# A change to a kernel

A Trainium2 kernel in raw Bass. Each change is traced through the code before it is run; then its result is given, and at the end why.

## The inputs

From the reference program:

~~~python
D_MODEL = 1024
BATCH = 1
SEQ = 128
DEPTH = 2
DEC_BATCH = 1
DEC_SEQ = 256
PAST_LEN = 128
GRID_W = 64
N_MIXERS = 2
N_LAYERS_A = (DEPTH + 1) // 2
N_LAYERS_B = DEPTH // 2
HD_A = 64
H_A = D_MODEL // (2 * HD_A)
H_B = 16
HD_B = D_MODEL // H_B
NA_KH = 8
NA_KW = 16
ROPE_BASE = 10000.0
N_GROUPS = 4
EXP_PER_GROUP = 8
N_EXPERTS = N_GROUPS * EXP_PER_GROUP
TOP_K = 2
D_EXPERT = 512
MOE_BLOCK = 128
Q_BLOCK = 128
LN_EPS = 1e-5
DEEPNORM_ALPHA = (2.0 * DEPTH) ** 0.25
DEEPNORM_BETA = (8.0 * DEPTH) ** -0.25
kernel_name = 'hybrid_diffattn_natten_hmoe_prefix_step'
_drawn_inputs = setup_inputs
def setup_inputs(seed: int = 0) -> dict:
    key = jax.random.key(seed)
    ks = jax.random.split(key, 26)
    f32 = jnp.float32
    D = D_MODEL
    def nrm(k, shape, scale):
        return jax.random.normal(k, shape, f32) * scale
    return {
        'x_prompt': nrm(ks[0], (BATCH, SEQ, D), 1.0),
        'x_sample': nrm(ks[1], (DEC_BATCH, DEC_SEQ, D), 1.0),
        'cache_a_k': nrm(ks[2], (DEC_BATCH, N_LAYERS_A, PAST_LEN, 2 * H_A, HD_A), 1.0),
        'cache_a_v': nrm(ks[3], (DEC_BATCH, N_LAYERS_A, PAST_LEN, H_A, 2 * HD_A), 1.0),
        'cache_b_k': nrm(ks[4], (DEC_BATCH, N_LAYERS_B, PAST_LEN, H_B, HD_B), 1.0),
        'cache_b_v': nrm(ks[5], (DEC_BATCH, N_LAYERS_B, PAST_LEN, H_B, HD_B), 1.0),
        'c': nrm(ks[6], (DEC_BATCH, D), 1.0),
        'c_ctx': nrm(ks[7], (D,), 1.0),
        'w_ada': nrm(ks[8], (DEPTH, D, 6 * D), 0.5 * D ** -0.5),
        'b_ada': nrm(ks[9], (DEPTH, 6 * D), 0.02),
        'ln_g': 1.0 + nrm(ks[10], (DEPTH, 2, D), 0.02),
        'ln_b': nrm(ks[11], (DEPTH, 2, D), 0.02),
        'w_qkv_a': nrm(ks[12], (N_LAYERS_A, D, 3 * D), D ** -0.5),
        'lam_a': nrm(ks[13], (N_LAYERS_A, 4, HD_A), 0.1),
        'subln_a': 1.0 + nrm(ks[14], (N_LAYERS_A, 2 * HD_A), 0.02),
        'w_o_a': nrm(ks[15], (N_LAYERS_A, D, D), DEEPNORM_BETA * D ** -0.5),
        'w_qkv_b': nrm(ks[16], (N_LAYERS_B, D, 3 * D), D ** -0.5),
        'rpb_b': nrm(ks[17], (N_LAYERS_B, H_B, 2 * NA_KH - 1, 2 * NA_KW - 1), 0.02),
        'w_o_b': nrm(ks[18], (N_LAYERS_B, D, D), DEEPNORM_BETA * D ** -0.5),
        'w_rg': nrm(ks[19], (DEPTH, D, N_GROUPS), D ** -0.5),
        'b_rg': nrm(ks[20], (DEPTH, N_GROUPS), 0.01),
        'w_re': nrm(ks[21], (DEPTH, D, N_EXPERTS), D ** -0.5),
        'b_re': nrm(ks[22], (DEPTH, N_EXPERTS), 0.01),
        'w_gate': nrm(ks[23], (DEPTH, N_EXPERTS, D, D_EXPERT), D ** -0.5),
        'w_up': nrm(ks[24], (DEPTH, N_EXPERTS, D, D_EXPERT), D ** -0.5),
        'w_down': nrm(ks[25], (DEPTH, N_EXPERTS, D_EXPERT, D), DEEPNORM_BETA * D_EXPERT ** -0.5),
    }
def setup_inputs(seed=0):
    import zlib
    import numpy as np
    out = dict(_drawn_inputs(seed))
    spreads = {}
    factors = {'cache_b_k': 6.238,
     'cache_b_v': 5.197,
     'lam_a': 8.0,
     'subln_a': 31.501,
     'rpb_b': 200.0,
     'b_rg': 54.463,
     'b_re': 64.0}
    for name, (base, spread) in spreads.items():
        noise = np.random.default_rng([zlib.crc32(name.encode()), seed]).standard_normal(out[name].shape)
        drawn = base * np.exp(spread * noise) if base else spread * noise
        out[name] = jnp.asarray(drawn.astype(out[name].dtype))
    for name, factor in factors.items():
        out[name] = (out[name] * factor).astype(out[name].dtype)
    return out
~~~

## The kernel

This version passes the check below. Parts that the changes do not touch are left out, as marked.

~~~python
from contextlib import ExitStack
import math
import numpy as np
import concourse.bass as bass
from concourse import mybir
P = 128
D = 1024
KD = D // P
NT = 3
LAYERS = 2
HEADS = 16
HD = 64
# ... lines 13 to 20 left out
G = 4
BLK = P // G
FW = DE // G
W = 2 * FW
WD = D // G
NB = (NT * P * TOPK + NE * (BLK - 1)) // BLK
NBX = NB + 2
RING = 6
BASE = (RING, 0, 2 * RING)
# ... lines 30 to 50 left out
NTHR = NT * P // BLK
N_CUM = NE + BUFS
C_ID, C_POS, C_TRI, C_ONE, C_IOTA, C_TOK, C_ROPE, C_WIN, C_BASE, C_LOW, C_THR, C_SPARE, C_SKIP, C_PIECE, C_SEL, C_PAR, C_ZERO = np.cumsum(
# ... lines 54 to 62 left out
def constants():
# ... lines 64 to 66 left out
    c[:, C_POS:C_POS + P] = p[None, :] % BLK
# ... lines 68 to 82 left out
    c[:, C_THR:C_THR + NTHR] = BLK * np.arange(NTHR)[None, :]
# ... lines 84 to 86 left out
    c[:, C_SPARE] = TOPK * NT * P + 1 + p % BLK
    c[:, C_SKIP] = 2.0 * NT * P * (p % BLK)
    c[:, C_PIECE] = p // BLK
    for j in range(G):
        c[j, C_SEL + j * BLK:C_SEL + j * BLK + 2] = 1.0
    return c
def backbone_kernel(nc, x_prompt, x_sample, cache_a_k, cache_a_v, cache_b_k, cache_b_v, c, c_ctx,
# ... lines 94 to 97 left out
    with ctx:
        def sb(name, shape, dt=F32):
            return ctx.enter_context(nc.sbuf_tensor(name, shape, dt))
# ... lines 101 to 103 left out
        def sem(name):
            return ctx.enter_context(nc.semaphore(name))
        def sem2(name):
            return [sem(f"{name}_{l}") for l in range(LAYERS)]
        cst = sb("cst", [P, C_ZERO])
        x = sb("x", [P, NT, D])
        modb = sb("modb", [P, 4, D])
        wr = sb("wr", [P, LAYERS, KD, NG + NE])
        br = sb("br", [P, LAYERS, NG + NE])
        condr = sb("condr", [P, 2, KD])
        cond = sb("cond", [P, KD, BLK])
        modT = sb("modT", [P, 2, 2, KD])
        lnc = sb("lnc", [P, 2, KD])
        nmr = sb("nmr", [P, NT])
        lamb = sb("lamb", [P, 4 * HD])
        lam = sb("lam", [P, 4])
        negm = sb("negm", [P, 2, 2])
        most = sb("most", [P, 4])
        sums = sb("sums", [P, 2, 2, PAIRS])
        sqs = sb("sqs", [P, 2, 4])
        hvar = sb("hvar", [P, 4])
        hrs = sb("hrs", [P, 2, 4])
        htmp = sb("htmp", [P, 4])
        hpol = sb("hpol", [P, 4])
        subc = sb("subc", [P, KD])
        rsum = sb("rsum", [P, 2 * HEADS])
        st = sb("st", [P, 4, 6])
        mv = sb("mv", [P, NT, 2])
        var = sb("var", [P, 8])
        newt = sb("newt", [P, 8])
        rstd = sb("rstd", [P, 8])
        gatew = sb("gatew", [P, 2, NT])
        sloti = sb("sloti", [P, 2 * NT], I32)
        tokf = sb("tokf", [P, NBX + 8])
        gatef = sb("gatef", [P, NBX + 8])
# ... lines 139 to 144 stand in the diff
        qkv, hT, qT, kT, kctx, vctx, o = overlay([
            ("qkv", [P, NT, 3 * D], F32), ("hT", [P, KD, NT * P], F32), ("qT", [P, KD, NT * P], F32),
            ("kT", [P, KD, 4 * P], F32), ("kctx", [P, D], F32), ("vctx", [P, D], F32), ("o", [P, NT, D], F32)])
        sb("large_region", [P, 2 * RING * CH])
        rope, t1 = overlay([("rope", [P, 4, 512], F32), ("t1", [P, D], F32)])
        (btab,) = overlay([("btab", [P, HEADS * BM * GRID_W], F32)])
        yo, xg, place, tokens, xs, gt, _, mst, mbias, sg, hp, hm = overlay([
            ("yo", [P, 2, WD], F32), ("xg", [P, LANES, WD], F32),
            ("place", [P, NT * P], F32), ("tokens", [P, NT * P], F32), ("xs", [P, KD, BLK], F32), ("gt", [P, 2, WD], F32),
            ("small_gap", [P, 3136 - ((LANES + 4) * WD + KD * BLK + 2 * NT * P)], F32), ("mst", [P, 2, 512], F32),
            ("mbias", [G, 2, 512], F32), ("sg", [P, FW], F32), ("hp", [P, FW], F32), ("hm", [P, G, BLK], F32)])
        sb("small_region", [P, 6144])
        hTf = hT[:, :, :].rearrange("p k n -> p (k n)")
        prob = [hTf[:, 768 * i:768 * (i + 1)].rearrange("p (h n) -> p h n", h=2) for i in range(2)]
# ... lines 159 to 164 stand in the diff
        def tile_ps(t):
            return ps_t[:, 1024 * t:1024 * (t + 1)]
        def acc_at(j, t):
            return (j, t * WD) if t < 2 else (4 + j // 2, j % 2 * WD)
        def acc_tile(t):
            if t < 2:
                return ps[:, 0:G, t * WD:(t + 1) * WD]
            return ps[:, G:G + 2, :].rearrange("p b (j w) -> p (b j) w", w=WD)
        ident = cst[:, C_ID:C_ID + P]
        ones = cst[:, C_ONE:C_ONE + P]
        tri = cst[:, C_TRI:C_TRI + P]
        mdram = nc.dram_tensor("mdram", (LAYERS, 2, 6 * D), F32).ap()
        xmod = nc.dram_tensor("xmod", (NT * P, D), F32).ap()
        bpad = nc.dram_tensor("bpad", (2, HEADS * BM, BREP, P), F32).ap()
        ld_small = sem("ld_small")
        ld_x, ld_wr, cond_zero, lnc_ld = sem("ld_x"), sem("ld_wr"), sem("cond_zero"), sem("lnc_ld")
        st_land = [sem(f"st_land{i}") for i in range(RING)]
# ... lines 182 to 188 stand in the diff
        lam_rdy = sem("lam_rdy")
        pad_done, x2_done = sem("pad_done"), sem("x2_done")
        gt_ld, x2_added = sem("gt_ld"), sem("x2_added")
        bias_ld = sem("bias_ld")
        ld_cond = sem("ld_cond")
        out_done = sem("out_done")
        ctx_ld = sem2("ctx_ld")
        h_rdy, hT_ps, hT_rdy = sem2("h_rdy"), sem2("hT_ps"), sem2("hT_rdy")
        qkv_done, qkv_ev = sem2("qkv_done"), sem2("qkv_ev")
        wo_done = sem2("wo_done")
        roped = sem("roped")
        qk_ps, qT_ev, kT_ev = sem2("qk_ps"), sem2("qT_ev"), sem2("kT_ev")
# ... lines 201 to 204 left out
        rt_pe, rt_dve, rt_act = sem2("rt_pe"), sem2("rt_dve"), sem("rt_act")
        tab_rdy, tok_rdy, rt_free = sem("tab_rdy"), sem("tok_rdy"), sem("rt_free")
        lg_rdy, sel_rdy, key_rdy, key_ps = sem("lg_rdy"), sem("sel_rdy"), sem("key_rdy"), sem("key_ps")
        moe_land = [[sem(f"moe_land{l}_{i}") for i in range(RING)] for l in range(LAYERS)]
        gu_used, dn_used = sem2("gu_used"), sem2("dn_used")
        idx_rdy = sem2("idx_rdy")
        gath = [[sem(f"gath{l}_{i}") for i in range(LANES)] for l in range(LAYERS)]
        xs_rdy, sg_rdy, hm_rdy = sem2("xs_rdy"), sem2("sg_rdy"), sem2("hm_rdy")
        yo_rdy, y_added, y_third = sem2("yo_rdy"), sem2("y_added"), sem2("y_third")
        pe_steps = sem("pe_steps")
        pool_steps, sp_steps = sem("pool_steps"), sem("sp_steps")
        sq_done, sq_rdy, hn_rdy = sem("sq_done"), sem("sq_rdy"), sem("hn_rdy")
        x_rdy, nmr_rdy = sem2("x_rdy"), sem("nmr_rdy")
        h_last, y_out = sem("h_last"), sem("y_out")
        QKV_A = KD
        WO0 = [QKV_A + 12 + 4 * KD]
        ADA1 = WO0[0] + WO_N
        QKV_B = ADA1 + KD
        WO0.append(QKV_B + 12)
        MOE0 = [QKV_B, WO0[1] + WO_N]
        def qkv_chunk(l, c):
            return QKV_B + c if l else QKV_A + 3 * c + 2 * max(c - 8, 0)
        def ada_chunk(i, k):
# ... lines 228 to 242 stand in the diff
        UNITS = NT * PAIRS
        ADA_BANK = (6, 6, 7, 6, 7, 1)
        def wait_chunk(eng, n):
            eng.wait_ge(st_land[n % RING], 16 * (n // RING + 1))
        def table(eng, col, lo, hi):
            return eng.value_load(tabi[0:1, bass.ds(col, 1)] if not isinstance(col, int) else tabi[0:1, col:col + 1],
                                  min_val=lo, max_val=hi)
        def wait_apart(eng, step, s, value):
            eng.wait_ge(s, value)
            eng.sem_inc(step, 1)
        def taken(l, s, start):
            return (gu_used[l], start * 2 + (s // 2 + 1)) if s < GU else (dn_used[l], start * 2 + (s - GU + 1))
        def read_up(b):
            return b * 2 + 4
        block = ctx.enter_context(nc.Block())
        @block.sync
        def _(sp):
            def load_ada(i, k):
# ... lines 261 to 267 stand in the diff
                    .then_inc(st_land[n % RING], 16)
            for k in range(KD):
                load_ada(0, k)
            for l in range(LAYERS):
                wq = w_qkv[l].rearrange("a (k p) n -> p (a k) n", k=KD)
                for cidx in range(12):
                    n = qkv_chunk(l, cidx)
                    g, ck = cidx // 4, cidx % 4
                    sp.wait_ge(st_free, n + 1)
                    if l and cidx < RING:
                        wait_apart(sp, sp_steps, *taken(0, n % RING, n_all))
                    sp.dma_start(raw[:, n % RING, :].rearrange("p (k n) -> p k n", k=2),
                                 wq[:, 2 * ck:2 * ck + 2, g * D:(g + 1) * D]).then_inc(st_land[n % RING], 16)
# ... lines 281 to 284 left out
                for c in range(WO_N):
                    n = WO0[l] + c
                    sp.wait_ge(st_free, n + 1)
                    sp.dma_start(raw[:, n % RING, :].rearrange("p (k n) -> p k n", k=2),
                                 wo[:, 2 * c:2 * c + 2, :]).then_inc(st_land[n % RING], 16)
# ... lines 290 to 292 left out
                def load(i, e, base, freed):
                    landed = i * 16
                    for s in range(RING):
                        if freed is None:
                            last = MOE0[l] - 1 - (MOE0[l] - 1 - s) % RING if i == 1 else MOE0[l] - 1 - (KD if l == 0 else 0)
                            sp.wait_ge(st_free, RING + last + 1)
# ... lines 299 to 325 left out
                with sp.Fori(BUFS, n_load) as i:
                    load(i, table(sp, T_LIST + i, 0, NE - 1), table(sp, T_BASE + i, 0, 2 * RING),
                         table(sp, T_FREE + i, 0, NB))
                landed = n_load * 16
                for s in range(RING):
                    wait_apart(sp, sp_steps, moe_land[l][s], landed)
                for s in range(RING):
# ... lines 333 to 339 left out
        def _(pool):
# ... lines 341 to 348 left out
            def rows(l, cnd, vec):
                return mdram[l, cnd:cnd + 1, vec * D:(vec + 1) * D].to_broadcast([P, D])
            def load_mod(l, stage):
                for cnd in range(2):
                    for i, vec in enumerate((3 * stage + 1, 3 * stage)):
                        pool.dma_start(modb[:, 2 * cnd + i, :], rows(l, cnd, vec)).then_inc(mod_ld, 16)
            def load_gates(l):
                for cnd in range(2):
                    pool.dma_start(lnb[:, cnd, :], rows(l, cnd, 2)).then_inc(lnb_ld, 16)
            def load_gate_pieces(l):
                for cnd in range(2):
                    for j in range(G):
                        pool.dma_start(gt[j * BLK:(j + 1) * BLK, cnd, :],
                                       mdram[l, cnd:cnd + 1, 5 * D + j * WD:5 * D + (j + 1) * WD].to_broadcast([BLK, WD]))\
# ... lines 363 to 366 left out
            def chain(ins):
                pool.drain()
                return ins
            for l in range(LAYERS):
                ck, cv = ((cache_a_k, cache_a_v), (cache_b_k, cache_b_v))[l]
                if l == 0:
                    pool.wait_ge(st_free, RING + KD)
                pool.dma_start(kctx[:, :], ck[0, 0].rearrange("t h d -> t (h d)")).then_inc(ctx_ld[l], 16)
# ... lines 375 to 377 left out
                    pool.wait_ge(x_rdy[0], NT)
                    pool.wait_ge(mblk_saved[0], 64)
                    pool.wait_ge(mblk_saved[1], 96)
                    for hf in range(2):
                        for qh in range(BREP):
                            src = bass.AP(tensor=bpad.tensor, offset=hf * HEADS * BM * BREP * P + 63 - 8 * qh,
                                          ap=[[P - 1, 8], [BREP * P, HEADS * BM], [1, GRID_W]])
                            q0 = 64 * hf + 8 * qh
                            pool.dma_start(btab[q0:q0 + 8, :].rearrange("p (a n) -> p a n", n=GRID_W), src)                                .then_inc(bias_ld, 16)
                nk, nv = ((new_a_k, new_a_v), (new_b_k, new_b_v))[l]
                pool.wait_ge(qkv_ev[l], 6)
                pool.dma_start(nk[0, 0].rearrange("t h d -> t (h d)"), qkv[:, 0, D:2 * D]).then_inc(out_done, 16)
# ... lines 390 to 395 stand in the diff
                def head_norm(q):
                    t, half = q // 2, q % 2
                    s0, ss, r = sums[:, t % 2, 0, 4 * half:4 * half + 4], sqs[:, half, :], hrs[:, half, :]
                    pool.wait_ge(exp_done[l], 4 * q + 4)
                    chain(pool.tensor_scalar(hvar[:, :], s0, EPS, None, ALU.mult))
                    chain(pool.tensor_tensor(hvar[:, :], hvar[:, :], s0, ALU.mult))
                    pool.wait_ge(sq_rdy, q + 1)
                    if q >= 2:
                        pool.wait_ge(o_ev[l], q - 1)
                    chain(pool.tensor_tensor(hvar[:, :], hvar[:, :], ss, ALU.add))
                    ri = r.bitcast(I32)
                    chain(pool.tensor_scalar(ri, hvar[:, :].bitcast(I32), -0.5, float(0x5F3759DF), ALU.mult, ALU.add))
# ... lines 408 to 429 left out
                load_affine(l, 0, modb)
# ... lines 431 to 433 left out
                def gather(b, lane):
# ... lines 435 to 438 left out
                    pool.indirect_dma_start(out=xg[:, lane, :], out_offset=None,
                                            in_=xmod.rearrange("r (j w) -> (r j) w", j=G),
                                            in_offset=bass.IndirectOffsetOnAxis(ap=at, axis=0),
                                            bounds_check=G * NT * P - 1, oob_is_err=False)\
# ... lines 443 to 453 left out
                load_affine(l, 1, modb)
# ... lines 455 to 469 left out
        def _(act):
            small = 0
            def load(dst, src):
                nonlocal small
# ... lines 474 to 477 left out
            act.dma_start(cst[:, :], consts[:, 0:C_ZERO]).then_inc(ld_x, 16)
# ... lines 479 to 482 left out
            act.activation(cond[:, :, 0:2].rearrange("p k c -> p c k"), condr[:, :, :], ACT.Silu).then_inc(cond_rdy, 1)
# ... lines 484 to 486 left out
            def take_ada(i):
                act.wait_ge(st_free, RING + ada_chunk(i, KD - 1) + 1)
                if i == 2 or i == 5:
                    act.wait_ge(mt_ps, 1 + i // 5)
                if i > 2:
                    act.wait_ge(mblk_saved[i % 2], 32 * ((i - 1) // 2))
                act.activation(mst[:, i % 2, :], ps[:, ADA_BANK[i], :], ACT.Copy).then_inc(mblk_ev, 1)
                if i:
                    act.wait_ge(mblk_ev, i + 1)
                    lo = (i % 3) * CH
                    for c in range(2):
                        act.dma_start(mdram[i // 3, c, lo:lo + CH].rearrange("(j n) -> j n", j=G), mst[c:P:BLK, i % 2, :])\
                            .then_inc(mblk_saved[i % 2], 16)
                if i == 3:
                    for r, w in enumerate((ln_g, ln_b)):
                        act.dma_start(mst[2 + r:2 * BLK:BLK, 1, :], w[0, 1].rearrange("(j n) -> j n", j=2)).then_inc(lnc_ld, 16)
# ... lines 503 to 505 left out
            take_ada(0)
# ... lines 507 to 522 left out
                    act.wait_ge(done, t + 1)
                    act.activation(dst[:, :, t * P:(t + 1) * P], tile_ps(t).rearrange("p (k n) -> p k n", k=KD),
                                   ACT.Copy).then_inc(ready, 1)
            for l in range(LAYERS):
                if l:
                    for t in range(NT):
                        act.wait_ge(hT_ps[l], t + 1)
                        for k in range(KD // 2 if t else KD):
                            take_h(t, k).then_inc(hp_act, 1)
                for g in range(3):
                    for t in range(NT):
                        if t < NT - 1:
                            act.wait_ge(qkv_done[l], 2 * g + t + 1)
# ... lines 536 to 545 stand in the diff
                def exps(u):
                    t = u // PAIRS
                    n = keys[t]
                    e = prob[u % 2]
                    act.wait_ge(negm_rdy[l], u + 1)
                    if u >= 2:
                        act.wait_ge(pT_done[l], u - 1)
                    for h in range(2):
                        ins = act.activation(e[:, h, 0:n], ps[:, 2 * (u % 2) + h, 0:n], ACT.Exp,
                                             bias=negm[:, u % 2, h:h + 1], accum_out=sums[:, t % 2, h, u % PAIRS:u % PAIRS + 1])
                    ins.then_inc(exp_done[l], 1)
                def take_pT(u):
# ... lines 558 to 588 left out
                if l == 0:
                    take_ada(5)
# ... lines 591 to 598 left out
                if l == 0:
                    act.wait_ge(nmr_rdy, 1)
                    for t in range(2):
                        act.activation(x[:, t, :].rearrange("p (j w) -> p j w", j=G), acc_tile(t), ACT.Identity,
                                       bias=nmr[:, t:t + 1], scale=rstd[:, t:t + 1])\
                            .then_inc(h_rdy[1], 1)
        @block.tensor
        def _(pe):
            mm = nc.tensor.matmul
            pe.sem_inc(st_free, RING)
            for l in range(LAYERS):
                pe.sem_inc(gu_used[l], 2)
# ... lines 611 to 629 stand in the diff
                return a[:, k * P:(k + 1) * P]
            def transpose_tiles(src, ready, done, rows=by_stride, tiles=range(NT), least=NT):
                for t in tiles:
                    pe.wait_ge(ready, min(t + 1, least))
                    for k in range(KD):
                        ins = nc.tensor.transpose(tile_ps(t)[:, k * P:(k + 1) * P], rows(src(t), k), ident)
                    ins.then_inc(done, 1)
            def project(lhs, nk, k0, slot, last, tile_done):
                for kk in range(nk):
                    k = k0 + kk
                    for t in range(NT):
                        for hf in range(2):
                            ins = mm(ps[:, 2 * t + hf, :], lhs[:, k, t * P:(t + 1) * P],
                                     raw[:, slot, kk * D + hf * 512:kk * D + (hf + 1) * 512],
# ... lines 644 to 646 left out
                ins.then_inc(st_free, 1)
# ... lines 648 to 658 left out
            pe.wait_ge(mblk_ev, 1)
            turn_mod(0, 7)
            for l in range(LAYERS):
# ... lines 662 to 664 left out
                else:
                    pe.wait_ge(mblk_ev, 6)
                    pe.wait_ge(h_rdy[l], 2)
                    transpose_tiles(lambda t: x[:, t, :], h_rdy[l], hT_ps[l], by_run, range(2))
                    pe.wait_ge(h_last, 1)
                    transpose_tiles(lambda t: x[:, t, :], h_rdy[l], hT_ps[l], by_run, (2,), 2)
                    pe.wait_ge(hp_act, 3 * KD)
                    pe.wait_ge(hp_dve, 2 * KD)
                for g in range(3):
                    if g:
                        pe.wait_ge(qkv_ev[l], 3 * g)
                    for ck in range(4):
                        n = qkv_chunk(l, 4 * g + ck)
# ... lines 678 to 685 stand in the diff
                    pe.wait_ge(roped, 4)
                    pe.wait_ge(mblk_ev, 5)
                pe.wait_ge(qkv_ev[l], 9)
                pe.wait_ge(ctx_ld[l], 32)
                for j in range(PAIRS):
                    bq, bk = 4 + 2 * (j % 2), 5 + 2 * (j % 2)
                    if j >= 2:
                        pe.wait_ge(qT_ev[l], j - 1)
                        pe.wait_ge(kT_ev[l], j - 1)
                    for t in range(NT):
                        ins = nc.tensor.transpose(ps[:, bq, t * P:(t + 1) * P], qkv[:, t, j * P:(j + 1) * P], ident)
                    ins.then_inc(qk_ps[l], 1)
# ... lines 698 to 709 left out
                def scores(u):
# ... lines 711 to 713 left out
                    for h in range(2):
                        ins = mm(ps[:, 2 * (u % 2) + h, 0:keys[t]],
# ... lines 716 to 728 left out
                def attend(u):
# ... lines 730 to 733 left out
                    if l == 0:
                        if u % 4 == 0 and u >= 8:
                            pe.wait_ge(o_ev[l], u // 4 - 1)
                        for i in range(nk):
                            ins = mm(tile_ps(3)[:, lo:lo + P], probT[u % 2][:, 0, i * P:(i + 1) * P], values(t, i, lo, lo + P),
                                     start=(i == 0), stop=(i == nk - 1))
                    else:
                        if u >= 2:
                            pe.wait_ge(o_ev[l], u - 1)
                        for i in range(nk):
                            for h in range(2):
                                ins = mm(ps[HD * h:HD * (h + 1), 6 + u % 2, 0:P], values(t, i, lo + HD * h, lo + HD * (h + 1)),
# ... lines 746 to 756 left out
                if l == 0:
                    pe.wait_ge(mblk_ev, 4)
# ... lines 759 to 765 left out
                def wo_tile(t):
                    for c in range(WO_N):
# ... lines 768 to 770 left out
                        for kk in range(2):
                            k = 2 * c + kk
                            for hf in range(2):
                                ins = mm(ps[:, 2 * t + hf, :], oT[:, k, t * P:(t + 1) * P],
                                         raw[:, n % RING, kk * D + hf * 512:kk * D + (hf + 1) * 512],
                                         start=(k == 0), stop=(k == KD - 1))
                        if t == NT - 1:
                            ins.then_inc(st_free, 1)
# ... lines 779 to 790 left out
                def logits(t):
                    pe.wait_ge(xT_rdy[l], t + 1)
                    for k in range(KD):
                        if t == NT - 1 and k == KD // 2:
                            pe.wait_ge(xT_rdy[l], NT + 1)
                        ins = mm(ps[:, 6 if t else 7, t * w36:(t + 1) * w36], qT[:, k, t * P:(t + 1) * P], wr[:, l, k, :],
# ... lines 797 to 817 left out
                for t in range(NT):
                    mm(ps[0:NE, 5, 0:1], a_all[:, t, :], ones[:, 0:1], start=(t == 0), stop=(t == NT - 1))
                for t in range(NT):
                    ins = mm(ps[0:1, 5, 64:64 + NE], ones[:, 0:1], a_all[:, t, :], start=(t == 0), stop=(t == NT - 1))
                ins.then_inc(rt_pe[l], 1)
                def running(t):
                    for i in range(t + 1):
                        mm(ps[:, 7, t * NE:(t + 1) * NE], tri if i == t else ones, a_all[:, i, :],
# ... lines 826 to 829 left out
                mm(ps[0:NE, 3, P:P + NE], ones[0:1, 0:NE], rt[0:1, 1400:1400 + NE], start=True, stop=True)
                mm(ps[0:NE, 3, P + NE:P + NE + 1], rt[0:1, 1400:1400 + NE], ones[0:1, 0:1], start=True, stop=True)\
# ... lines 832 to 835 left out
                mm(ps[0:NE, 4, 0:2], rt[0:NE, 1440:1440 + NE], rt[0:NE, 600:602], start=True, stop=True)
                mm(ps[:, 6, 256:257], ones[0:NE, :], rt[0:NE, 601:602], start=True, stop=True)
                mm(ps[:, 3, 0:NE], rt[0:NE, 640:768], rt[0:NE, 1440:1440 + NE], start=True, stop=True).then_inc(rt_pe[l], 1)
                waves(7, 8)
                pe.wait_ge(rt_dve[l], 4)
                mm(ps[0:1, 6, T_LIST:T_LIST + NE], cst[0:NE, C_TOK:C_TOK + 1], rt[0:NE, 800:832], start=True, stop=True)
                mm(ps[0:1, 6, T_CUM:T_CUM + N_CUM], rt[0:NE, 600:601], rt[0:NE, 2304:2304 + N_CUM], start=True, stop=True)
                mm(ps[0:1, 6, T_NBLK:T_NBLK + 1], rt[0:NE, 600:601], ones[0:NE, 0:1], start=True, stop=True)\
                    .then_inc(rt_pe[l], 1)
                for i in range(2 * NT):
                    pe.wait_ge(rt_dve[l], 5 + i)
                    ins = mm(ps[:, 7, 64:64 + NBX], rt[:, 2400 + i * P:2400 + (i + 1) * P],
                             rt[:, 3200 + i * NBX:3200 + (i + 1) * NBX], start=(i == 0), stop=(i == 2 * NT - 1))
                ins.then_inc(rt_pe[l], 1)
                if l == 0:
                    pe.wait_ge(mblk_ev, 6)
# ... lines 852 to 854 left out
                for j in range(G):
                    mm(ps[:, j, :].rearrange("p (t w) -> p t w", t=2), ident, x[:, 0:2, j * WD:(j + 1) * WD],
                       start=True, stop=False)
                for bank in range(G, 2 * NT):
                    mm(ps[:, bank, :], place[:, 0:P], cst[:, 0:512], start=True, stop=False)
                pe.wait_ge(rt_dve[l], 11)
                for i in range(2 * NT):
                    ins = mm(ps[:, 7, 0:NBX], rt[:, 2400 + i * P:2400 + (i + 1) * P],
# ... lines 863 to 869 left out
                def add_block(b, last=False):
                    wait_apart(pe, pe_steps, y_added[l], b + 1)
                    pe.wait_ge(yo_rdy[l], b + 1)
                    for n, step in enumerate((((0, 2), (1, 0), (2, 2), (3, 0)), ((0, 0), (1, 1), (2, 0), (3, 1)),
# ... lines 874 to 876 left out
                        for j, t in step:
                            bank, at = acc_at(j, t)
                            ins = mm(ps[:, bank, at:at + WD], place[j * BLK:(j + 1) * BLK, t * P:(t + 1) * P],
                                     yo[j * BLK:(j + 1) * BLK, min(t, 1), :], start=False,
# ... lines 881 to 884 left out
                def gate_up(b, slot, landed):
                    pe.wait_ge(xs_rdy[l], b + 1)
                    for half in range(2):
# ... lines 888 to 890 left out
                        for kk in range(4):
                            k = 4 * half + kk
                            for j in range(G):
                                ins = mm(ps[j * BLK:(j + 1) * BLK, 6, 0:W].rearrange("p (a f n) -> p a f n", a=2, f=G),
                                         xs[:, k, :],
                                         w[:, :, kk * DE:(kk + 1) * DE].rearrange("p a (f j n) -> p a f j n", f=G, j=G)
                                         [:, :, :, j, :], start=(k == 0), stop=(k == KD - 1))
                        ins.then_inc(gu_used[l], 1)
                def down(b, slot, landed):
                    pe.wait_ge(hm_rdy[l], b + 1)
                    for c in range(2):
                        pe.wait_ge(moe_land[l][GU + c], landed)
                        for q in range(2):
                            for j in range(G):
                                ins = mm(ps[j * BLK:(j + 1) * BLK, 7, 0:WD], hm[:, 2 * c + q, :],
# ... lines 906 to 923 left out
                for bank in range(G, 2 * NT):
                    ins = mm(ps[:, bank, :], ident, x[:, 2, (bank - G) * 512:(bank - G + 1) * 512], start=False, stop=False)
                ins.then_inc(x2_added, 1)
                pe.wait_ge(x2_added, l + 1)
                with pe.Fori(0, n_duo) as duo:
                    for turn in range(2):
                        expert(n_trip * BUFS + duo * 2 + turn, turn)
                add_block(table(pe, T_NALL, 24, NB + LEAST - 2), True)
        @block.vector
        def _(dve):
            v = nc.vector
            def chain(ins):
# ... lines 936 to 941 stand in the diff
                v.tensor_scalar(modT[:, 1, :, :].rearrange("p c (h k) -> p c h k", h=2), mt[:, 1, 0:2], 1.0, None, ALU.add)
                dve.drain()
            def take_h(t, k):
                c = min(t, 1)
                v.tensor_scalar(hT[:, k, t * P:(t + 1) * P], tile_ps(t)[:, k * P:(k + 1) * P], modT[:, 1, c, k:k + 1],
                                modT[:, 0, c, k:k + 1], ALU.mult, ALU.add).then_inc(hp_dve, 1)
            dve.wait_ge(mt_ps, 1)
            take_mod(7)
            dve.sem_inc(mt_rdy, 1)
            for k in range(KD):
                take_h(0, k)
            dve.wait_ge(ld_small, 16 * (1 + P // 16))
# ... lines 954 to 970 left out
            def fold(l, stage):
                dve.wait_ge(lnb_ld, 128 * l + 64)
                dve.wait_ge(mod_ld, 64 * (l + 1))
                for sc in (0, 2):
                    chain(v.scalar_tensor_tensor(t1[:, :], modb[:, sc, :], 1.0, lnb[:, 3, :], ALU.add, ALU.mult))
                    v.tensor_tensor(modb[:, sc + 1, :], t1[:, :], modb[:, sc + 1, :], ALU.add)
                    chain(v.scalar_tensor_tensor(modb[:, sc, :], modb[:, sc, :], 1.0, lnb[:, 2, :], ALU.add, ALU.mult))
            def layer_norm_rows(l):
                dve.wait_ge(lnb_ld, 128 * l + 64)
                for t in range(NT):
# ... lines 981 to 983 left out
                    else:
                        dve.wait_ge(st_free, RING + MOE0[l] - (KD if l == 0 else 0))
# ... lines 986 to 989 left out
                    dve.drain()
# ... lines 991 to 994 left out
                    chain(v.scalar_tensor_tensor(t1[:, :], x[:, t, :], mv[:, t, 0:1], modb[:, sc, :], ALU.subtract, ALU.mult))
                    v.scalar_tensor_tensor(o[:, t, :], t1[:, :], r, modb[:, sc + 1, :], ALU.mult, ALU.add)\
                        .then_inc(xm_rdy[l], 1)
                    dve.drain()
# ... lines 999 to 1012 left out
            def measure(t):
                parts = [ps[:, j, t * WD:(t + 1) * WD] for j in range(G)] if t < 2 else [ps[:, G + i, :] for i in range(2)]
                for i, part in enumerate(parts):
                    v.bn_stats(st[:, i, :], part)
                dve.drain()
                chain(v.bn_aggr(mv[:, t, :], st[:, 0:len(parts), :].rearrange("p a b -> p (a b)")))
            def in_pieces(row):
                return row.rearrange("p (j w) -> p j w", j=G)
            def finish(t):
                chain(v.scalar_tensor_tensor(in_pieces(t1[:, :]), acc_tile(t), mv[:, t, 0:1], in_pieces(modb[:, 2, :]),
                                             ALU.subtract, ALU.mult))
                v.scalar_tensor_tensor(x[:, t, :], t1[:, :], rstd[:, t:t + 1], modb[:, 3, :], ALU.mult, ALU.add)\
                    .then_inc(x_rdy[1], 1)
                dve.drain()
# ... lines 1027 to 1032 stand in the diff
                                .rearrange("p h a b j -> p (h a) b j")
                            tb = C_ROPE + (t - 1) * 64
                            cosb = cst[:, tb:tb + 32].unsqueeze(1).to_broadcast([P, HEADS, 32])\
                                .rearrange("p h (a j) -> p h a j", a=2)
                            sinb = cst[:, tb + 32:tb + 64].unsqueeze(1).to_broadcast([P, HEADS, 32])\
                                .rearrange("p h (a j) -> p h a j", a=2)
                            x1, x2 = (hv[:, :, b, :].rearrange("p (h a) j -> p h a j", a=2) for b in range(2))
                            tmp = [rope[:, i, :].rearrange("p (h a j) -> p h a j", h=HEADS, a=2) for i in range(4)]
                            v.tensor_tensor(tmp[0], x1, cosb, ALU.mult)
                            v.tensor_tensor(tmp[1], x2, sinb, ALU.mult)
                            v.tensor_tensor(tmp[2], x2, cosb, ALU.mult)
                            chain(v.tensor_tensor(tmp[3], x1, sinb, ALU.mult))
# ... lines 1045 to 1050 stand in the diff
                        part = btab[:, f * 512:(f + 1) * 512].rearrange("p (a n) -> p a n", n=GRID_W)
                        v.tensor_tensor(part, part, cst[:, C_WIN:C_WIN + GRID_W].unsqueeze(1).to_broadcast([P, 8, GRID_W]),
                                        ALU.add)
                    dve.drain()
                for j in range(PAIRS):
                    dve.wait_ge(qk_ps[l], 2 * j + 2)
                    v.tensor_copy(kT[:, j, :], ps[:, 5 + 2 * (j % 2), :]).then_inc(kT_ev[l], 1)
                def maxima(u):
                    t, j = u // PAIRS, u % PAIRS
                    n = keys[t]
                    sc = ps[:, 2 * (u % 2):2 * (u % 2) + 2, :]
                    dve.wait_ge(sc_done[l], u + 1)
# ... lines 1063 to 1071 left out
                    dve.drain()
# ... lines 1073 to 1086 left out
                def take_o(q):
# ... lines 1088 to 1099 left out
                    dve.drain()
# ... lines 1101 to 1150 left out
                for t in range(NT):
                    v.tensor_scalar(tokens[:, t * P:(t + 1) * P], cst[:, C_IOTA:C_IOTA + P], float(t * P), None, ALU.add)
# ... lines 1153 to 1155 left out
                dve.drain()
# ... lines 1157 to 1164 left out
                iota = cst[:, C_IOTA:C_IOTA + P]
# ... lines 1166 to 1169 left out
                def first_max(vals, n, mx, one):
                    tmp = col(288, NT * n).rearrange("p (t n) -> p t n", t=NT)
                    low = cst[:, C_LOW:C_LOW + n].unsqueeze(1).to_broadcast([P, NT, n])
# ... lines 1173 to 1226 left out
                chain(v.tensor_scalar(rt[0:NE, 608:608 + NTHR], cst[0:NE, C_THR:C_THR + NTHR], cnt, None, ALU.is_lt))
                chain(v.tensor_reduce(rt[0:NE, 600:601], rt[0:NE, 608:608 + NTHR], AX, ALU.add))
                v.tensor_copy(rt[0:NE, 601:602], rt[0:NE, 608:609])
                v.tensor_scalar(rt[0:NE, 640:768], cst[0:NE, C_ONE:C_ONE + P], rt[0:NE, 600:601], None, ALU.mult)
# ... lines 1231 to 1246 left out
                dve.drain()
# ... lines 1248 to 1250 left out
                chain(v.tensor_scalar(col(768, NE), ps[:, 3, 0:NE], float(BLK), None, ALU.mult))
# ... lines 1252 to 1257 left out
                v.tensor_single_scalar(si[:, 0:6], sloti[:, :], BLK.bit_length() - 1, op=ALU.arith_shift_right)
                chain(v.tensor_single_scalar(si[:, 6:12], sloti[:, :], BLK - 1, op=ALU.bitwise_and))
# ... lines 1260 to 1262 left out
                for k in range(TOPK):
                    v.tensor_scalar(rowf.rearrange("p (t k) -> p t k", k=TOPK)[:, :, k], cst[:, C_TOK:C_TOK + NT],
                                    1.0 + k * NT * P, None, ALU.add)
                dve.drain()
                for i in range(2 * NT):
                    v.tensor_scalar(col(2400 + i * P, P), cst[:, C_POS:C_POS + P], sf[:, 6 + i:7 + i], None, ALU.is_equal)
# ... lines 1269 to 1277 left out
                chain(v.scalar_tensor_tensor(tok, empty, cst[:, C_SKIP:C_SKIP + 1], tokf[:, 0:NBX], ALU.mult, ALU.add))
                chain(v.tensor_scalar(tok, tok, 0.0, float(G), ALU.max, ALU.mult))
                v.tensor_scalar(toki[:, 0:NBX], tok, cst[:, C_PIECE:C_PIECE + 1], None, ALU.add).then_inc(tok_rdy, 1)
                v.scalar_tensor_tensor(a_slot, a_slot, 0.0, col(1700, 2 * NT).unsqueeze(2).to_broadcast([P, 2 * NT, NBX]),
                                       ALU.is_gt, ALU.mult).then_inc(rt_dve[l], 1)
                count, third, rest, spare, more, turned = (one_row(a, 1) for a in range(2045, 2051))
                di = one_row(2044, 1).bitcast(I32)
                dummies, cum, paired, tail = (one_row(a, N_CUM) for a in (1500, 1600, 1640, 1680))
                chain(v.tensor_scalar(count, ps[0:1, 6, 256:257], float(LEAST), None, ALU.max))
                chain(v.tensor_scalar(di, count, 43.0, None, ALU.mult))
                v.tensor_tensor(spare, count, ps[0:1, 6, 256:257], ALU.subtract)
# ... lines 1289 to 1291 left out
                chain(v.scalar_tensor_tensor(rest, third, -float(BUFS), count, ALU.mult, ALU.add))
# ... lines 1293 to 1302 left out
                chain(v.tensor_scalar(paired, cst[0:1, C_PAR:C_PAR + N_CUM], rest, float(BASE[0]), ALU.is_equal, ALU.mult))
                chain(v.tensor_tensor(paired, paired, cst[0:1, C_BASE:C_BASE + N_CUM], ALU.subtract))
                chain(v.tensor_tensor(paired, paired, tail, ALU.mult))
                v.tensor_tensor(tabi[:, T_BASE:T_TRIO], paired, cst[0:1, C_BASE:C_BASE + N_CUM], ALU.add)
# ... lines 1307 to 1315 left out
                dve.drain()
# ... lines 1317 to 1325 left out
                dve.drain()
# ... lines 1327 to 1344 left out
                def body(b, lane, lanes, turn):
                    hidden(b)
                    take_x(b + 1, (lane + 1) % lanes, turn + (lane + 1) // lanes)
                    if isinstance(b, int) and b == 0:
                        dve.wait_ge(gt_ld, 32 * G * (l + 1))
# ... lines 1350 to 1353 left out
                for lane in range(LANES):
                    body(lane, lane, LANES, 0)
                    if lane == 0:
                        dve.wait_ge(lnb_ld, 128 * l + 96)
                        chain(centre_rows(NT - 1, modb))
                    if lane == 1:
                        spread_rows(NT - 1, modb).then_inc(x2_done, 1)
                        dve.drain()
# ... lines 1362 to 1370 left out
                dve.drain()
# ... lines 1372 to 1379 left out
                if l == 0:
# ... lines 1381 to 1392 left out
                    for t in range(NT):
                        scale_rows(t, modb)
# ... lines 1395 to 1425 left out
~~~

## The check

Each version is built for the chip and then run in the instruction-level simulator with its race detector on. The run must end, and the outputs must be finite and agree with the reference within bounds. A version can fail by a data race, a semaphore race, a deadlock, NaN or inf, wrong values, a read of memory that it has not written, or a refusal by the build. The simulator fills memory that was never written with NaN and refuses most reads of bytes that still belong to an earlier tile.

## Change 1, to the kernel above

~~~diff
--- before.py
+++ after.py
@@ -139,6 +139,7 @@
         toki = sb("toki", [P, NBX + 8], I32)
         idx = sb("idx", [P, LANES], I32)
         tabi = sb("tabi", [1, T_N], I32)
+        one_col = sb("one_col", [P, 2, BLK])
         (ring,) = overlay([("ring", [P, BUFS * RING, CH], F32)])
         raw = ring[:, 0:RING, :]
         sb("raw_region", [P, RING * CH])
@@ -159,6 +160,7 @@
         probT = [hTf[:, 768 * (2 + i):768 * (3 + i)].rearrange("p (h n) -> p h n", h=2) for i in range(2)]
         oT = qT
         lnb = kT[:, :, :].rearrange("p k n -> p (k n)").rearrange("p (v d) -> p v d", v=4)
+        acc = modb[:, :, :].rearrange("p (c v) d -> p c (v d)", c=2)
         rt = kT[:, :, :].rearrange("p k n -> p (k n)")
         ps_t = ctx.enter_context(nc.psum_tensor("ps", [P, 8 * 512], F32))
         ps = ps_t[:, :].rearrange("p (b n) -> p b n", b=8)
@@ -182,7 +184,7 @@
         st_free = sem("st_free")
         cond_rdy = sem("cond_rdy")
         mt_ps, mt_rdy, hp_act, hp_dve = sem("mt_ps"), sem("mt_rdy"), sem("hp_act"), sem("hp_dve")
-        mbias_ld = sem("mbias_ld")
+        mbias_ld, ada_dve = sem("mbias_ld"), sem("ada_dve")
         mblk_saved = [sem(f"mblk_saved{i}") for i in range(2)]
         mblk_ev = sem("mblk_ev")
         mod_ld, mod_used, lnb_ld = sem("mod_ld"), sem("mod_used"), sem("lnb_ld")
@@ -228,15 +230,16 @@
             if i == 0:
                 return k
             if i < 3:
-                a = (i - 1) * KD + k
-                return qkv_chunk(0, a // 2) + 1 + a % 2
+                return qkv_chunk(0, k) + 3 - i
             if i < 5:
-                a = (i - 3) * KD + k
-                return qkv_chunk(0, 8 + a // 4) + 1 + a % 4
+                return qkv_chunk(0, 8 + k // 2) + 1 + 2 * (4 - i) + k % 2
             return ADA1 + k
         def waves_of(c):
-            first, count = (2 * c, 2) if c < 8 else (4 * c - 16, 4)
-            return [(1 + a // KD, a % KD) for a in range(first, first + count)]
+            if c < 8:
+                return [(2, c), (1, c)]
+            return [(i, 2 * (c - 8) + a) for i in (4, 3) for a in range(2)]
+        SUMMED = [(2, k) for k in range(KD)] + [(4, k) for k in range(2, KD)]
+        MBIAS = (16, 48, 48, 80, 80, 96)
         w_qkv, w_o = [w_qkv_a, w_qkv_b], [w_o_a, w_o_b]
         keys = [P, 3 * P, 3 * P]
         key0 = [0, P, P]
@@ -261,7 +264,7 @@
                 n = ada_chunk(i, k)
                 lo = (i % 3) * CH
                 sp.wait_ge(st_free, n + 1)
-                if k == 0:
+                if k == (2 if 0 < i < 5 else 0):
                     sp.dma_start(mbias[:, i % 2, :], b_ada[i // 3, lo:lo + CH].rearrange("(j n) -> j n", j=G))\
                         .then_inc(mbias_ld, 16)
                 sp.dma_start(raw[:, n % RING, :], w_ada[i // 3].rearrange("(p k) n -> p k n", k=KD)[:, k, lo:lo + CH])\
@@ -390,6 +393,7 @@
                 pool.wait_ge(qkv_ev[l], 9)
                 pool.dma_start(nv[0, 0].rearrange("t h d -> t (h d)"), qkv[:, 0, 2 * D:3 * D]).then_inc(out_done, 16)
                 if l == 0:
+                    pool.wait_ge(st_free, RING + ada_chunk(4, KD - 1) + 1)
                     pool.wait_ge(mblk_saved[0], 32)
                     pool.wait_ge(mblk_saved[1], 32)
                 load_mod(l, 1)
@@ -536,10 +540,9 @@
                         else:
                             act.wait_ge(st_free, RING + qkv_chunk(l, 4 * g + 3) + 1)
                         act.activation(qkv[:, t, g * D:(g + 1) * D], tile_ps(t), ACT.Copy).then_inc(qkv_ev[l], 1)
-                    if l == 0:
-                        take_ada(1 + g)
-                    if l == 0 and g == 2:
-                        take_ada(4)
+                    if l == 0 and g:
+                        take_ada(2 * g - 1)
+                        take_ada(2 * g)
                 for j in range(PAIRS):
                     act.wait_ge(qk_ps[l], 2 * j + 1)
                     act.activation(qT[:, j, :], ps[:, 4 + 2 * (j % 2), 0:NT * P], ACT.Copy, scale=SCALE).then_inc(qT_ev[l], 1)
@@ -611,19 +614,38 @@
                 pe.sem_inc(dn_used[l], 2)
             pe.wait_ge(cond_rdy, 1)
             lo, hi, after = (pe.alloc_register(n) for n in ("block_lo", "block_hi", "block_after"))
+            summed = 0
             def ada_wave(i, k):
-                if k == 2:
-                    pe.wait_ge(mbias_ld, 16 * (i + 1))
+                nonlocal summed
+                n = ada_chunk(i, k)
+                if (i, k) in SUMMED:
+                    pe.wait_ge(ada_dve, SUMMED.index((i, k)) + 1)
+                    if k < KD - 1:
+                        summed += 1
+                        return
+                    for c in range(2):
+                        for j in range(G):
+                            mm(ps[j * BLK:(j + 1) * BLK, ADA_BANK[i], :], one_col[:, c, :], acc[:, c, j * 512:(j + 1) * 512],
+                               start=(i == 2 and c == 0), stop=False)
+                    pe.wait_ge(mbias_ld, MBIAS[i])
+                    for j in range(G):
+                        ins = mm(ps[j * BLK:(j + 1) * BLK, ADA_BANK[i], :], cst[0:G, C_SEL + j * BLK:C_SEL + (j + 1) * BLK],
+                                 mbias[:, i % 2, :], start=False, stop=True)
+                    ins.then_inc(st_free, 1 + summed)
+                    summed = 0
+                    return
+                if k == (KD - 1 if i else 2):
+                    pe.wait_ge(mbias_ld, MBIAS[i])
                 if k == KD - 1:
                     for j in range(G):
                         mm(ps[j * BLK:(j + 1) * BLK, ADA_BANK[i], :], cst[0:G, C_SEL + j * BLK:C_SEL + (j + 1) * BLK],
                            mbias[:, i % 2, :], start=False, stop=False)
-                n = ada_chunk(i, k)
                 wait_chunk(pe, n)
                 for j in range(G):
                     ins = mm(ps[j * BLK:(j + 1) * BLK, ADA_BANK[i], :], cond[:, k, :],
                              raw[:, n % RING, j * 512:(j + 1) * 512], start=(k == 0), stop=(k == KD - 1))
-                ins.then_inc(st_free, 1)
+                ins.then_inc(st_free, 1 + summed)
+                summed = 0
             def by_stride(a, k):
                 return a.rearrange("p (c k) -> p k c", k=KD)[:, k, :]
             def by_run(a, k):
@@ -678,8 +700,8 @@
                         wait_chunk(pe, n)
                         project(hT, 2, 2 * ck, n % RING, ck == 3, qkv_done[l])
                         if l == 0:
-                            if g == 2 and ck in (0, 2):
-                                pe.wait_ge(mblk_ev, 2 + ck // 2)
+                            if g == 2 and ck == 0:
+                                pe.wait_ge(mblk_ev, 3)
                             for i, kk in waves_of(4 * g + ck):
                                 ada_wave(i, kk)
                 if l == 0:
@@ -936,6 +958,20 @@
                 dve.drain()
                 return ins
             v.memset(cond[:, :, :], 0.0).then_inc(cond_zero, 1)
+            chain(v.memset(one_col[:, :, :], 0.0))
+            for cnd in range(2):
+                v.memset(one_col[:, cnd, cnd:cnd + 1], 1.0)
+            def add_ada(i, k):
+                n = ada_chunk(i, k)
+                wait_chunk(dve, n)
+                for cnd in range(2):
+                    w, by, to = raw[:, n % RING, :], cond[:, k, cnd:cnd + 1], acc[:, cnd, :]
+                    if k == (0 if i == 2 else 2):
+                        ins = v.tensor_scalar(to, w, by, None, ALU.mult)
+                    else:
+                        ins = v.scalar_tensor_tensor(to, w, by, to, ALU.mult, ALU.add)
+                ins.then_inc(ada_dve, 1)
+                dve.drain()
             def take_mod(bank):
                 mt = ps[:, bank, :].rearrange("p (k v h c) -> p v c h k", k=4, v=2, h=2)
                 v.tensor_copy(modT[:, 0, :, :].rearrange("p c (h k) -> p c h k", h=2), mt[:, 0, 0:2])
@@ -1027,6 +1063,8 @@
             for l in range(LAYERS):
                 if l == 0:
                     for g in range(2):
+                        for a in range(4 * g, 4 * g + 4):
+                            add_ada(2, a)
                         dve.wait_ge(qkv_ev[l], 3 * (g + 1))
                         for t in range(1, NT):
                             hv = qkv[:, t, g * D:(g + 1) * D].rearrange("p (h a b j) -> p h a b j", a=2, b=2, j=16)\
@@ -1045,6 +1083,9 @@
                             v.tensor_tensor(x1, tmp[0], tmp[1], ALU.subtract)
                             v.tensor_tensor(x2, tmp[2], tmp[3], ALU.add).then_inc(roped, 1)
                             dve.drain()
+                    dve.wait_ge(st_free, RING + ada_chunk(2, KD - 1) + 1)
+                    for a in range(2, KD):
+                        add_ada(4, a)
                 else:
                     dve.wait_ge(bias_ld, 32 * BREP)
                     for f in range(12):
~~~

### Trace

1. The hunks in order.
- New SBUF `one_col` [P,2,32], 256 B per partition.
- `acc`, a view of `modb` as [P,2,2048].
- Semaphore `ada_dve`.
- `ada_chunk`/`waves_of` are reordered; `SUMMED` and `MBIAS` are new.
- sp's `mbias` load moves to k==2 for i=1..4.
- Pool gains a `st_free` wait before `load_mod`.
- ACT's `take_ada` calls are regrouped.
- PE's `ada_wave` gains a summed path on banks 7 and 7, with lumped `st_free` increments.
- PE's `mblk_ev` wait becomes 3 at g==2, ck==0.
- DVE gets the `one_col` memsets, `add_ada`, and calls for wave 2 and for wave 4 (k≥2).

2. Chunk numbers. QKV_A=8 and `qkv_chunk(0,c)` = 8+3c+2·max(c-8,0). For c=0 it is 8, with (2,0)=9 and (1,0)=10. For c=7 it is 29, with (2,7)=30 and (1,7)=31. For c=8 it is 32, with (4,0),(4,1)=33,34 and (3,0),(3,1)=35,36. For c=11 it is 47, with (4,6)=48, (4,7)=49, (3,6)=50, (3,7)=51. Then WO0[0]=8+12+32=52. `wo[:, 2*c:2*c+2]` over KD=8 gives WO_N=4, so ADA1=56. `waves_of` yields the same order as `ada_chunk`, so the numbering is consistent.

3. `st_free` counts. (2,0) waits `ada_dve` 1 and sets summed=1; (1,0) increments by 2, which closes chunks 9 and 10. At c=7, (2,7) increments by 1 and (1,7) by 1. At c=9, (4,2),(4,3) are summed, (3,2) increments by 3 and (3,3) by 1. At c=11 project brings `st_free` to 6+48=54, (4,7) adds 2 for 56, (3,6) gives 57, (3,7) gives 58. Every total agrees with RING + chunks. A slot is released only by a PE instruction behind its `ada_dve` wait, so DVE's read of `raw` is over by then. At most two chunks are held back in a ring of six, so sp can still land (3,2).

4. Does the sum have the right rows? `one_col[:, c, :]` has its 1.0 in column c, so the [32,512] output has the partition sum in row c and zeros elsewhere. That matches `cond`'s two used columns and `mst[c:P:BLK]`. For i=2, `start=(i == 2 and c == 0)` starts each quadrant once, and the c=1 matmuls add. The Trainium skill's PSUM page clears the bits per bank and written quadrant, so starting quadrant j leaves the other quadrants' bits alone. For i=4, (4,0) starts on PE and the rest accumulate. DVE's first term is k=0 for i=2 and k=2 for i=4. The values are right.

5. Who wrote the new operands? `one_col` is written by DVE memsets before `add_ada`, and PE's first read follows `ada_dve` 8. `cond` is read on DVE after `dve.wait_ge(mt_ps, 1)`, which PE signals after `cond_rdy`. In-place `acc` updates are separated by `dve.drain()`. Bank 7 is first written by (2,7) after `ada_dve` 8, behind DVE's `take_mod(7)` and its drain.

6. Reuse of `acc`. Wave 4 overwrites it after `dve.wait_ge(st_free, RING + ada_chunk(2, KD - 1) + 1)` = 37, reached by (2,7)'s own increment. Pool's `load_mod(0,1)` writes `modb` after `RING + ada_chunk(4, KD - 1) + 1` = 56, reached by (4,7)'s increment. Both orderings close.

7. Could the regrouping deadlock? DVE does (2,0..3), waits `qkv_ev` 3, ropes, then does (2,4..7). PE at c=4 needs `qkv_ev` 3 and `ada_dve` 5, and neither depends on later PE work. ACT evicts g=1, then takes waves 1 and 2, which need `st_free` 38 and 37. PE at c=8 waits `mblk_ev` 3 and needs nothing later from ACT. Wave 4's additions need `qkv_ev` 6 through rope, which PE has also waited for before g=2. No cycle.

8. ACT's `mst` slots. take 3 waits `mblk_saved[1]` 32 from take 1; take 4 waits `mblk_saved[0]` 32 from take 2. Waves 3 and 4 rewrite banks 6 and 7 only after `mblk_ev` 3. This holds.

9. Now `mbias`, slot i%2. Loads go in the order i=0, 2, 1, 4, 3, 5, giving 16, 32, 48, 64, 80, 96, in line with `MBIAS`. The load at (2,2), n=6+9=15, waits 16, meaning chunks 0..9 are free; i=0's reader was chunk 7. The load at (4,2), n=8+27+2+1=38, waits 39, meaning chunks 0..32; i=2's reader was chunk 30. The load at (3,2), n=40, waits 41, meaning 0..34; i=1's reader was chunk 31. These three close.

10. Does the i=5 load close too? It stays at k==0: n=56, `sp.wait_ge(st_free, n + 1)` waits 57, and it writes `mbias[:, 1, :]`. By step 3, 57 is reached at the completion of (3,6), chunk 50. The last reader of `mbias[:, 1, :]` is (3,7), chunk 51: under `if k == KD - 1` PE issues four matmuls with `mbias[:, i % 2, :]`, i=3, after (3,6) has been issued. Only the matmul at the end of (3,7) raises `st_free` to 58, and the load does not wait for that value.

11. Could another wait order it? The preceding WO loads wait for at most 56. `mbias_ld` 80 on PE concerns the i=3 and i=4 loads and does not hold sp. Earlier `st_land` events of the ring say nothing about (3,7). Lines 290 to 292, where `load_ada(5, k)` presumably sits, are left out; the printed `load_ada` carries only the 57 wait. In the old numbering (3,7) had a=7, chunk `qkv_chunk(0, 9)`+4 = 41, well below 50, and wave 4 used the other slot. The change moved wave 3's end to chunk 51, so the old margin is gone.

12. Weight of the finding. The DMA write and PE's bias reads are unordered on the printed lines, whatever the timing. In practice the bytes may arrive after the read, since the matmul issues at once and the Trainium skill's DMA page gives a first-byte latency of about 0.6 µs on this queue. The values could therefore come out right, but a race detector compares ordering.

13. Forecast: the arithmetic, slots and `acc` reuse hold. The first fault met is the write-after-read on `mbias[:, 1, :]` between sp's load for (5,0) and PE's bias matmuls of (3,7), a data race. The remaining doubt is a wait in the unseen lines.

Verdict before the run: it fails with a data race (chance of passing: 10 in 100).

### Result

The version failed with a data race.

~~~text
RaceCondition: Single-core race (core 0)
WRITE(mbias) without proper synchronization with prior op READ(mbias) which is PE instruction #308, but this WRITE is only synchronized with PE instructions through #304. The current op is SDMA packets on HWDGE queue of SP (qSPDynamicHW) engines 0,1,2,3 (#61 on engine 0).
Prior Instruction I-2451 :  PE Matmult out=[dt.float32@ps_set+396288:[[4096, 32], [1, 512]]] in=[dt.float32@mbias_set+512:[[1024, 4], [1, 512]], dt.float32@cst_set+1013:[[1080, 4], [1, 32]]] start_tensor_calc=False stop_tensor_calc=False tile_size=(32, 32) tile_position=(0, 96) 
Current Instruction I-170 :  SP DMACopy wait:S[st_free]>=57 out=[dt.float32@mbias_set+512:[[1024, 4], [1, 512]]] in=[dt.float32@in_b_ada_dram_set+10240:[[512, 4], [1, 512]]] queue=qSPDynamicHW mode=Copy oob_is_err=True cce_op=AluOpType.bypass single_packet=False ant_dge_precooked=True  update:S[mbias_ld]+=16
~~~

## Trying a fix

Steps 10 and 11 found it. I-170 is the (5,0) bias load behind `st_free` 57; offset 512 is slot 1. PE #308, at tile (0, 96), is (3,7)'s j=3 bias read, past #304. The load needs at least 58; k==2 waits for 59, like waves 1 to 4.

~~~diff
--- before.py
+++ after.py
@@ -265,5 +265,5 @@
                 lo = (i % 3) * CH
                 sp.wait_ge(st_free, n + 1)
-                if k == (2 if 0 < i < 5 else 0):
+                if k == (2 if i else 0):
                     sp.dma_start(mbias[:, i % 2, :], b_ada[i // 3, lo:lo + CH].rearrange("(j n) -> j n", j=G))\
                         .then_inc(mbias_ld, 16)
~~~

At (5,2), n is 58 and the load waits for 59, past the 58 that (3,7) raises after its bias reads. It also follows PE's wait for `mbias_ld` 80. Chunk 58 already needed that count, and PE uses the bias only at k==7, so no new wait cycle arises. The load order and the 96 stay. The remaining risk is a later fault in the left-out lines that this race hid. Chance of passing: 88 in 100.

The patched version passed the check.

The run confirms the repair in the simulator; it was not run on a chip. The patch cures the fault: the load now waits for 59, which implies the 58 of (3,7). A wait of 58 would do, so k==1 was another place to mend. What is given up is the issue of block 5's bias ahead of the data chunks of k=0 and k=1. The change itself stays whole.

## Why change 1 failed

The deciding rule, a write must be ordered after the prior read of the same bytes, comes from the message. Before the change these lines were protected by the numbering: (3,7) was chunk 41 and brought `st_free` to 48, so the same wait of 57 covered it. On a chip nothing orders them either: block 5's bias could replace block 3's. Whether the bytes would land early enough is not run.

The trace in hindsight. Steps 9 to 11 decided it: recounting each `mbias` load against its slot's last reader left only the i=5 load, and the message confirms the pair.

Step 5 says "Bank 7 is first written by (2,7)", which is false: `turn_mod(0, 7)` uses that bank earlier and DVE reads it in `take_mod(7)`. The ordering it argued still stands through `ada_dve` 8.

Step 11 rested on left-out lines for the place of block 5's loads; the wait printed in the message settles that doubt. The pass of the patched version agrees with the closures of steps 3 to 9.

To carry over. When chunks that share a counting semaphore are renumbered, recompute for every reload of a side buffer whether its awaited count, or another wait, covers that slot's last reader, including the reload whose line kept its old condition.
